# A change to a kernel

A Trainium2 kernel in Tile. Each change is traced through the code before it is run; then its result is given, and at the end why.

## The inputs

From the reference program:

~~~python
D_MODEL = 1024
BATCH = 1
SEQ = 2048
DEPTH = 1
GRID_W = 64
CTX_LEN = 256
N_MIXERS = 4
N_MOD = 6
EPS = 1e-6
FFN_HIDDEN = -(-8 * D_MODEL // (3 * 256)) * 256
GLA_HEADS = 4
GLA_QK = D_MODEL // 2
GLA_VD = D_MODEL
GLA_DK = GLA_QK // GLA_HEADS
GLA_DV = GLA_VD // GLA_HEADS
GLA_RANK = 16
GLA_GATE_NORM = 16.0
GLA_CHUNK = 64
GLA_IN = 2 * GLA_QK + GLA_VD + D_MODEL + 2 * GLA_RANK
HY_SHORT = 3
HY_BANDS = 16
HY_EMB = 1 + 2 * HY_BANDS
HY_FILTER_DIM = 64
HY_DECAY_TARGET = 1e-2
HY_FAST_DECAY = 0.3
HY_SLOW_DECAY = 1.5
ML_HEADS = 4
ML_INNER = 2 * D_MODEL
ML_DH = ML_INNER // ML_HEADS
ML_BLOCK = 4
ML_NBLOCKS = ML_INNER // ML_BLOCK
ML_CONV = 3
ML_CHUNK = 64
S5_GROUP = 16
S5_GROUPS = D_MODEL // S5_GROUP
S5_STATE = 64
S5_DT_MIN = 1e-3
S5_DT_MAX = 1e-1
N_GLA = (DEPTH + 3) // N_MIXERS
N_HY = (DEPTH + 2) // N_MIXERS
N_ML = (DEPTH + 1) // N_MIXERS
N_S5 = DEPTH // N_MIXERS
kernel_name = 'hybrid_gla_hyena_mlstm_s5_trunk'
~~~

The reference program's inputs, by name, type and shape:

~~~text
x: float32 [1, 2048, 1024]
c: float32 [1, 1024]
ctx: float32 [1, 256, 1024]
c_ctx: float32 [1024]
mod_w: float32 [1, 1024, 6144]
mod_b: float32 [1, 6144]
norm_g: float32 [1, 4, 1024]
ffn_w_in: float32 [1, 1024, 5632]
ffn_w_out: float32 [1, 2816, 1024]
gla_w_in: float32 [1, 1024, 3104]
gla_w_gate: float32 [1, 2, 16, 512]
gla_b_gate: float32 [1, 2, 512]
gla_norm_g: float32 [1, 256]
gla_w_out: float32 [1, 1024, 1024]
hy_w_in: float32 [0, 1024, 3072]
hy_conv_w: float32 [0, 3, 3072]
hy_conv_b: float32 [0, 3072]
hy_f_w1: float32 [0, 33, 64]
hy_f_b1: float32 [0, 64]
hy_f_w2: float32 [0, 64, 64]
hy_f_b2: float32 [0, 64]
hy_f_w3: float32 [0, 64, 2048]
hy_f_freq: float32 [0, 64]
hy_f_bias: float32 [0, 1024]
hy_w_out: float32 [0, 1024, 1024]
ml_w_in: float32 [0, 1024, 4096]
ml_conv_w: float32 [0, 3, 2048]
ml_conv_b: float32 [0, 2048]
ml_w_q: float32 [0, 512, 4, 4]
ml_w_k: float32 [0, 512, 4, 4]
ml_w_v: float32 [0, 512, 4, 4]
ml_w_gates: float32 [0, 2, 6144, 8]
ml_b_gates: float32 [0, 2, 8]
ml_norm_g: float32 [0, 2048]
ml_skip: float32 [0, 2048]
ml_w_out: float32 [0, 2048, 1024]
s5_lam_re: float32 [0, 2, 64, 64]
s5_lam_im: float32 [0, 2, 64, 64]
s5_log_dt: float32 [0, 2, 64]
s5_b_re: float32 [0, 64, 64, 16]
s5_b_im: float32 [0, 64, 64, 16]
s5_c_re: float32 [0, 64, 16, 64]
s5_c_im: float32 [0, 64, 16, 64]
s5_d: float32 [0, 1024]
s5_w_glu: float32 [0, 1024, 2048]
~~~

## The kernel

This version passes the check below. Parts that the changes do not touch are left out, as marked.

~~~python
from contextlib import ExitStack
import concourse.bass as bass
from concourse import mybir
from concourse.masks import make_identity
from concourse._compat import with_exitstack
F32 = mybir.dt.float32
F32R = mybir.dt.float32r
I32 = mybir.dt.int32
AF = mybir.ActivationFunctionType
ALU = mybir.AluOpType
PSUM = bass.MemoryType.PSUM
DRAM = bass.MemoryType.DRAM
D = 1024
S = 2048
SC = 256
F = 2816
H = 4
DK = 128
DV = 256
EPS = 1e-6
KT = D // 128
GT = 512
NG = S // GT
NC_ = S // 128
FT = F // 128
F_PARTS = ((0, 8), (8, 15), (15, 22))
@with_exitstack
def trunk(ctx, tc, x, cx, modw, cols, rows, consts, wqkr, wv, wglr, wgate, wout, w1, w2, out):
    nc = tc.nc
    sync = nc.sync
    st = nc.gpsimd
    cst = ctx.enter_context(tc.tile_pool(name="cst", bufs=1))
    dram = ctx.enter_context(tc.tile_pool(name="dram", bufs=1, space=DRAM))
    q_d = [dram.tile([H, 128, GT], F32, name=f"q_d{g}") for g in range(NG)]
    k_d = [dram.tile([H, 128, GT], F32, name=f"k_d{g}") for g in range(NG + 1)]
    v_d = [dram.tile([4, 128, D], F32, name=f"v_d{g}") for g in range(NG + 1)]
    r_d = [dram.tile([KT, 128, GT], F32, name=f"r_d{g}") for g in range(NG)]
    h2_d = [dram.tile([KT, 128, GT], F32, name=f"h2_d{g}") for g in range(NG)]
    l1_d = [dram.tile([128, D], F32, name=f"l1_d{c}") for c in range(NC_)]
    op_d = [dram.tile([128, D], F32, name=f"op_d{c}") for c in range(NC_)]
    ub_d = [dram.tile([128, D], F32, name=f"ub_d{c}") for c in range(NC_)]
    qb_d = [dram.tile([128, H, 128], F32, name=f"qb_d{c}") for c in range(NC_)]
    ident = cst.tile([128, 128], F32, name="ident")
    make_identity(nc, ident)
    col = cst.tile([128, 100], F32, name="col")
    sync.dma_start(out=col, in_=cols)
    nhalf = cst.tile([128, 4], F32, name="nhalf")
    nc.gpsimd.memset(nhalf, -0.5)
    mcol = cst.tile([128, 3, 3, KT], F32, name="mcol")
    A_d = [dram.tile([1, D], F32, name=f"A_d{j}") for j in range(2)]
    lnDb = cst.tile([128, NC_ + 2, H, 2], F32, name="lnDb")
    fb = cst.tile([128, NC_, H], F32, name="fb")
    Tb = cst.tile([128, H, DV], F32, name="Tb")
    def split(src, hi, lo, e_hi="act"):
        if e_hi == "act":
            nc.scalar.copy(out=hi, in_=src)
        else:
            nc.vector.tensor_copy(out=hi, in_=src)
        nc.vector.tensor_sub(out=lo, in0=src, in1=hi.bitcast(F32))
    def rstd_of(pool, ss, n, width, tag):
        m = pool.tile([128, n], F32, name="m" + tag, tag="m" + tag, bufs=3)
        nc.gpsimd.tensor_scalar(out=m, in0=ss, scalar1=1.0 / width, scalar2=EPS, op0=ALU.mult, op1=ALU.add)
        rs = pool.tile([128, n], F32, name="r" + tag, tag="r" + tag, bufs=3)
        nc.gpsimd.tensor_tensor(out=rs, in0=m, in1=nhalf[:, 0:n], op=ALU.pow)
        return rs
    def mm3(ps, ahi, alo, bhi, blo, start, stop):
        nc.tensor.matmul(out=ps, lhsT=ahi, rhs=bhi, start=start, stop=False)
        nc.tensor.matmul(out=ps, lhsT=ahi, rhs=blo, start=False, stop=False)
        nc.tensor.matmul(out=ps, lhsT=alo, rhs=bhi, start=False, stop=stop)
    def norm_tile(pool, src, rtag):
        junk = pool.tile([128, D], F32, name="xh", tag="xh", bufs=4)
        ss = pool.tile([128, 1], F32, name="ss", tag="ss", bufs=3)
        nc.scalar.activation(out=junk, in_=src, func=AF.Square, accum_out=ss)
        rs = rstd_of(pool, ss, 1, float(D), rtag)
        nc.vector.tensor_scalar_mul(out=junk, in0=src, scalar1=rs[:, 0:1])
        return junk
    def transp_mod(psp, ptag, nb, xhs, k, dst, sc, sh):
        n = len(xhs)
        tp = psp.tile([128, 512], F32, name="tp", tag=ptag, bufs=nb)
        for t in range(n):
            nc.tensor.transpose(out=tp[:, 128 * t:128 * t + 128], in_=xhs[t][:, 128 * k:128 * k + 128], identity=ident)
        nc.scalar.activation(out=dst, in_=tp[:, 0:128 * n], func=AF.Identity, scale=sc, bias=sh)
    p1 = ExitStack()
    c1 = p1.enter_context(tc.tile_pool(name="c1", bufs=1))
    hp = p1.enter_context(tc.tile_pool(name="hp", bufs=2))
    wp = p1.enter_context(tc.tile_pool(name="wp", bufs=2))
    def norm_rows(src, nt):
        xhs = []
        for t in range(nt):
            xt = hp.tile([128, D], F32, name="xt", tag="xt", bufs=2)
            sync.dma_start(out=xt, in_=src[128 * t:128 * t + 128, :])
            xhs.append(norm_tile(hp, xt, "a"))
        return xhs
    xh_ctx = norm_rows(cx, SC // 128)
    none16 = cst.tile([128, 16], F32, name="none16")
    nc.gpsimd.memset(none16, -1.0)
    silu = cst.tile([128, 2, KT], F32, name="silu")
# ... lines 98 to 100 left out
    nc.vector.tensor_scalar_add(out=sil, in0=sil, scalar1=1.0)
    nc.gpsimd.tensor_tensor(out=sil, in0=sil, in1=none16, op=ALU.pow)
    nc.vector.tensor_mul(out=sil, in0=sil, in1=col[:, 0:16])
    siluT = silu.rearrange("p a k -> p k a")
    with tc.tile_pool(name="pro", bufs=1) as pro, tc.tile_pool(name="prop", bufs=1, space=PSUM) as prop:
        pm = [prop.tile([128, 512], F32, name=f"pm{n}") for n in range(4)]
        for k in range(KT):
            mw = pro.tile([128, 2048], F32, name="mw", tag="mw", bufs=4)
            for n in range(2):
                sync.dma_start(out=mw[:, 1024 * n:1024 * n + 1024], in_=modw[128 * k:128 * k + 128, 1024 * n:1024 * n + 1024])
            for n in range(4):
                nc.tensor.matmul(out=pm[n][0:2, :], lhsT=siluT[:, k, :], rhs=mw[:, 512 * n:512 * n + 512],
                                 start=(k == 0), stop=(k == KT - 1))
        mrow = pro.tile([2, 2048], F32, name="mrow")
        for n in range(4):
            nc.vector.tensor_copy(out=mrow[:, 512 * n:512 * n + 512], in_=pm[n][0:2, :])
        pmc = prop.tile([128, 16, 2], F32, name="pmc")
        for n in range(16):
            nc.tensor.transpose(out=pmc[:, n, :], in_=mrow[:, 128 * n:128 * n + 128], identity=ident[0:2, 0:2])
        for a in range(2):
            nc.vector.tensor_add(out=mcol[:, a, 0, :], in0=pmc[:, 0:8, a], in1=col[:, 16:24])
            nc.vector.tensor_add(out=mcol[:, a, 1, :], in0=pmc[:, 8:16, a], in1=col[:, 24:32])
            nc.vector.scalar_tensor_tensor(out=mcol[:, a, 1, :], in0=mcol[:, a, 1, :], scalar=1.0, in1=col[:, 64:72],
                                           op0=ALU.add, op1=ALU.mult)
    gp = p1.enter_context(tc.tile_pool(name="gp", bufs=1, reuse_waits="tile"))
    ps1 = p1.enter_context(tc.tile_pool(name="ps1", bufs=1, space=PSUM, reuse_waits="tile"))
    mask = [c1.tile([128, 128], I32, name=f"mask{z}") for z in range(2)]
    Mz = [c1.tile([128, 130], F32R, name=f"Mz{z}") for z in range(2)]
    Tf = gp.tile([128, H, DV], F32, name="Tf")
    wgl_hi = c1.tile([128, KT, 128], F32R, name="wgl_hi")
    wgl_lo = c1.tile([128, KT, 128], F32R, name="wgl_lo")
    glrS = [c1.tile([128, GT], F32R, name=f"glrS{i}") for i in range(2)]
    wg = [c1.tile([128, 512], F32R, name=f"wg{z}") for z in range(2)]
    ones = c1.tile([128, 128], F32, name="ones")
    nc.gpsimd.memset(ones, 1.0)
    def load_consts():
        ctf = hp.tile([128, D], F32, name="ctf", tag="xh", bufs=4)
        sync.dma_start(out=ctf[:, 0:516], in_=consts)
        for z in range(2):
            nc.vector.tensor_copy(out=mask[z], in_=ctf[:, 128 * z:128 * z + 128])
            nc.vector.tensor_copy(out=Mz[z], in_=ctf[:, 256 + 130 * z:256 + 130 * z + 130])
        lo = wgl_lo.rearrange("p k m -> p (k m)")
        t0 = hp.tile([128, D], F32, name="t0", tag="xh", bufs=4)
        sync.dma_start(out=t0, in_=wglr)
        split(t0, wgl_hi.rearrange("p k m -> p (k m)"), lo)
        for i in range(2):
            nc.vector.tensor_copy(out=glrS[i].rearrange("p (a b) -> p a b", b=128),
                                  in_=ones.unsqueeze(1).to_broadcast([128, 4, 128]))
        for z in range(2):
            t1 = hp.tile([128, D], F32, name="t1", tag="xh", bufs=4)
            sync.dma_start(out=t1[:, 0:512], in_=wgate[z])
            nc.vector.tensor_copy(out=wg[z], in_=t1[:, 0:512])
            nc.vector.tensor_sub(out=t1[:, 0:512], in0=t1[:, 0:512], in1=wg[z].bitcast(F32))
            nc.vector.tensor_scalar_mul(out=t1[:, 0:512], in0=t1[:, 0:512], scalar1=col[:, 99:100])
            nc.vector.scalar_tensor_tensor(out=wg[z], in0=wg[z].bitcast(F32), scalar=col[:, 98:99], in1=t1[:, 0:512],
                                           op0=ALU.mult, op1=ALU.add)
    def make_h(xhs, nt, a):
        hi = [hp.tile([128, GT], F32R, name="hhi", tag="hhi", bufs=10) for k in range(KT)]
        lo = [hp.tile([128, GT], F32R, name="hlo", tag="hlo", bufs=10) for k in range(KT)]
        n = 128 * nt
        for k in range(KT):
            hf = hp.tile([128, GT], F32, name="hf", tag="hf", bufs=2)
            transp_mod(ps1, "tp", 2, xhs, k, hf[:, 0:n], mcol[:, a, 1, k:k + 1], mcol[:, a, 0, k:k + 1])
            split(hf[:, 0:n], hi[k][:, 0:n], lo[k][:, 0:n], "dve")
        return hi, lo
    def load_w(src, tag, wpool, width=1024):
        w = wpool.tile([128, width], F32, name="wf" + tag, tag="wf" + tag, bufs=2)
        sync.dma_start(out=w, in_=src)
        hi = wpool.tile([128, width], F32R, name="whi" + tag, tag="whi" + tag, bufs=3)
        lo = wpool.tile([128, width], F32R, name="wlo" + tag, tag="wlo" + tag, bufs=3)
        split(w, hi, lo)
        return hi, lo
    ev = [0]
    def evac(dst, src):
        ev[0] += 1
        if ev[0] % 2:
            nc.scalar.copy(out=dst, in_=src)
        else:
            nc.vector.tensor_copy(out=dst, in_=src)
    def col_proj(src, h, n, dst):
        whi, wlo = load_w(src, "", wp)
        ps = ps1.tile([128, 512], F32, name="pj", tag="pj", bufs=2)
        for k in range(KT):
            mm3(ps[:, 0:n], whi[:, 128 * k:128 * k + 128], wlo[:, 128 * k:128 * k + 128], h[0][k][:, 0:n], h[1][k][:, 0:n],
                k == 0, k == KT - 1)
        sb = hp.tile([128, GT], F32, name="stg", tag="stg", bufs=2)
        evac(sb[:, 0:n], ps[:, 0:n])
        st.dma_start(out=dst, in_=sb[:, 0:n])
    def proj_v(h, g, dq, tp, cache):
# ... lines 190 to 192 left out
        ps = ps1.tile([128, 2, 256], F32, name="pj", tag="pj", bufs=2)
# ... lines 194 to 200 left out
        sb = hp.tile([128, 2, 256], F32, name="stg", tag="stg", bufs=2)
# ... lines 202 to 204 left out
    def proj_glr(h, n, i):
        ps = ps1.tile([128, 512], F32, name="pj", tag="pj", bufs=2)
        for k in range(KT):
            mm3(ps[:, 0:n], wgl_hi[:, k, :], wgl_lo[:, k, :], h[0][k][:, 0:n], h[1][k][:, 0:n], k == 0, k == KT - 1)
        nc.vector.tensor_copy(out=glrS[i][0:96, 0:n], in_=ps[0:96, 0:n])
        nc.vector.tensor_sub(out=glrS[i][32:64, 0:n], in0=ps[32:64, 0:n], in1=glrS[i][32:64, 0:n].bitcast(F32))
    prev = {"lnDf": None}
    def gla_stages(g, i, c, first):
        is_ctx = g == NG
        gc = (NC_ + c) if is_ctx else 4 * g + c
        e = {}
        def gtile(shape, name):
            return ps1.tile(shape, F32, name=name, tag="ga", bufs=4)
        def s0():
            e["kc"] = gp.tile([128, H, 128], F32, name="kc", tag="kc", bufs=1)
            sync.dma_start(out=e["kc"], in_=k_d[g][:, :, 128 * c:128 * c + 128].rearrange("h p t -> p h t"))
            if not is_ctx:
                e["qc"] = gp.tile([128, H, 128], F32, name="qc", tag="qc", bufs=1)
                sync.dma_start(out=e["qc"], in_=q_d[g][:, :, 128 * c:128 * c + 128].rearrange("h p t -> p h t"))
            vc = gp.tile([128, D], F32, name="vc", tag="vc", bufs=1)
            sync.dma_start(out=vc, in_=v_d[g][c])
            e["g"] = []
            for z in range(2):
                pre = gtile([128, 512], "pre")
                nc.tensor.matmul(out=pre, lhsT=glrS[i][:, 128 * c:128 * c + 128], rhs=wg[z], start=True, stop=True)
                ab = gp.tile([128, 512], F32, name="ab", tag="ab", bufs=2)
# ... lines 231 to 234 left out
                ghi = gp.tile([128, 512], F32R, name="ghi", tag="ghi", bufs=2)
                glo = gp.tile([128, 512], F32R, name="glo", tag="glo", bufs=2)
                split(ab, ghi, glo, "dve")
                e["g"].append((ghi, glo))
            e["vhi"] = gp.tile([128, D], F32R, name="vhi", tag="vhi", bufs=1)
            e["vlo"] = gp.tile([128, D], F32R, name="vlo", tag="vlo", bufs=1)
            split(vc, e["vhi"], e["vlo"])
        def s1():
            e["ks"], e["qs"] = [], []
            for z in range(2):
                ghi, glo = e["g"][z]
                eq = gp.tile([128, H, 128], F32, name="eq", tag="eq", bufs=2) if not is_ctx else None
                ek = gp.tile([128, H, 128], F32, name="ek", tag="ek", bufs=2)
                lnD = gp.tile([128, H, 2], F32, name="lnDf", tag="lnDf", bufs=2) if z == 0 else lnDb[:, gc]
                last = 127 if z == 0 else 0
                for hh in range(2):
                    B = gtile([128, 2, 130], "B")
# ... lines 252 to 268 left out
                if z == 0:
                    if prev["lnDf"] is not None:
                        fz = gp.tile([128, H], F32, name="fz", tag="fz", bufs=2)
# ... lines 272 to 275 left out
        def s2():
            e["pm"] = []
            if not is_ctx:
                for z in range(2):
                    sc = gtile([128, H, 128], "sc")
                    for h in range(H):
                        nc.tensor.matmul(out=sc[:, h, :], lhsT=e["ks"][z][:, h, :], rhs=e["qs"][z][:, h, :], start=True, stop=True)
                    p = gp.tile([128, H, 128], F32, name=f"p{z}", tag=f"p{z}", bufs=1)
                    nc.vector.tensor_tensor(out=p.bitcast(I32), in0=sc.bitcast(I32),
                                            in1=mask[z].unsqueeze(1).to_broadcast([128, H, 128]), op=ALU.bitwise_and)
                    e["pm"].append(p)
            e["kt"] = []
            for z in range(2):
# ... lines 289 to 291 left out
                khi = gp.tile([128, H, 128], F32R, name="khi", tag="khi", bufs=2)
                klo = gp.tile([128, H, 128], F32R, name="klo", tag="klo", bufs=2)
                split(kt, khi, klo)
                e["kt"].append((khi, klo))
            if not is_ctx:
                nc.vector.tensor_add(out=e["pm"][0], in0=e["pm"][0], in1=e["pm"][1])
                e["phi"] = gp.tile([128, H, 128], F32R, name="phi", tag="phi", bufs=1)
                e["plo"] = gp.tile([128, H, 128], F32R, name="plo", tag="plo", bufs=1)
                split(e["pm"][0], e["phi"], e["plo"], "dve")
                e["qhi"] = gp.tile([128, H, 128], F32R, name="qhi", tag="qhi", bufs=1)
                e["qlo"] = gp.tile([128, H, 128], F32R, name="qlo", tag="qlo", bufs=1)
                split(e["qs"][0], e["qhi"], e["qlo"], "dve")
                e["shi"] = gp.tile([128, H, DV], F32R, name="shi", tag="shi", bufs=1)
                e["slo"] = gp.tile([128, H, DV], F32R, name="slo", tag="slo", bufs=1)
# ... lines 306 to 310 left out
        def s3():
            vhi, vlo = e["vhi"], e["vlo"]
            for z in range(2):
                khi, klo = e["kt"][z]
                if z == 1 and not (is_ctx and c == 0):
                    ub = gp.tile([128, H, DV], F32, name="ub", tag="ub", bufs=1)
                for hh in range(2):
                    U = gtile([128, 2, DV], "U")
# ... lines 319 to 335 left out
                if z == 1:
                    if is_ctx and c == 1:
                        fx = gp.tile([128, H], F32, name="fx", tag="fx", bufs=1)
# ... lines 339 to 347 left out
            osb = gp.tile([128, H, DV], F32, name="osb", tag="osb", bufs=1)
# ... lines 349 to 358 left out
    def proj_units(g, h, n):
        u = [lambda: proj_glr(h, n, 1 if g == NG else g % 2)]
        cache = {}
        for hd in range(H):
            u.append(lambda hd=hd: col_proj(wqkr[4 + hd], h, n, k_d[g][hd][:, 0:n]))
        for dq in range(4):
            for tp in range(n // 256):
                u.append(lambda dq=dq, tp=tp: proj_v(h, g, dq, tp, cache))
        if g != NG:
            for hd in range(H):
                u.append(lambda hd=hd: col_proj(wqkr[hd], h, n, q_d[g][hd]))
            for j in range(KT):
                u.append(lambda j=j: col_proj(wqkr[8 + j], h, GT, r_d[g][j]))
        return u
    def mod_units():
        mp = hp
        us = []
        st8 = {}
        def accum(sg, k0):
            if k0 == 0:
                st8[sg] = mp.tile([128, D], F32, name="acc", tag="xh", bufs=4)
            acc = st8[sg]
            for k in range(k0, k0 + 4):
                mw = mp.tile([128, D], F32, name="xt", tag="xt", bufs=2)
                sync.dma_start(out=mw, in_=modw[128 * k:128 * k + 128, D * sg:D * sg + D])
                if k == 0:
                    nc.vector.tensor_scalar_mul(out=acc, in0=mw, scalar1=silu[:, 0, 0:1])
                else:
                    nc.vector.scalar_tensor_tensor(out=acc, in0=mw, scalar=silu[:, 0, k:k + 1], in1=acc,
                                                   op0=ALU.mult, op1=ALU.add)
        def finish(sg):
            acc = st8[sg]
            if sg in (2, 5):
                j = 0 if sg == 2 else 1
                A = mp.tile([128, D], F32, name="A", tag="xh", bufs=4)
                b1 = mp.tile([128, D], F32, name="xt", tag="xt", bufs=2)
                sync.dma_start(out=b1, in_=rows[2 * j:2 * j + 1, :].to_broadcast([128, D]))
                for n in range(2):
                    ps = ps1.tile([128, 512], F32, name="pj", tag="pj", bufs=2)
                    nc.tensor.matmul(out=ps, lhsT=ones, rhs=acc[:, 512 * n:512 * n + 512], start=True, stop=True)
                    nc.vector.tensor_add(out=A[:, 512 * n:512 * n + 512], in0=ps, in1=b1[:, 512 * n:512 * n + 512])
                b2 = mp.tile([128, D], F32, name="xt", tag="xt", bufs=2)
                sync.dma_start(out=b2, in_=rows[2 * j + 1:2 * j + 2, :].to_broadcast([128, D]))
                nc.vector.tensor_mul(out=A, in0=A, in1=b2)
                st.dma_start(out=A_d[j], in_=A[0:1, :])
            else:
                ps = ps1.tile([128, KT, 2], F32, name="pj", tag="pj", bufs=2)
                for k in range(KT):
                    nc.tensor.matmul(out=ps[:, k, :], lhsT=acc[:, 128 * k:128 * k + 128], rhs=ones[:, 0:2], start=True, stop=True)
                nc.vector.tensor_add(out=mcol[:, 2, sg - 3, :], in0=ps[:, :, 0], in1=col[:, 16 + 8 * sg:24 + 8 * sg])
                if sg == 4:
                    nc.vector.scalar_tensor_tensor(out=mcol[:, 2, 1, :], in0=mcol[:, 2, 1, :], scalar=1.0,
                                                   in1=col[:, 80:88], op0=ALU.add, op1=ALU.mult)
        for sg in (2, 3, 4, 5):
            for k0 in (0, 4):
                us.append(lambda sg=sg, k0=k0: accum(sg, k0))
            us.append(lambda sg=sg: finish(sg))
        return us
    load_consts()
    h = make_h(xh_ctx, SC // 128, 1)
# ... lines 419 to 425 left out
    for g in range(NG):
        h = hn[0]
        pu = proj_units(g, h, GT)
        nq = 17
        extra = {}
        xh_n = []
        if g + 1 < NG:
            for t in range(4):
                extra[18 + t] = lambda t=t: xh_n.extend(norm_rows(x[GT * (g + 1) + 128 * t:GT * (g + 1) + 128 * t + 128, :], 1))
        mu = mod_units() if g == 1 else []
        wait = 0
        for i, u in enumerate(pu):
            u()
            if i + 1 == nq:
# ... lines 440 to 462 left out
    fbf = fb.rearrange("p c h -> p (c h)")
    nc.scalar.activation(out=fbf, in_=fbf, func=AF.Exp)
    p1.close()
    p2 = ExitStack()
    c2 = p2.enter_context(tc.tile_pool(name="c2", bufs=1, reuse_waits="tile"))
    sp = p2.enter_context(tc.tile_pool(name="sp", bufs=2, reuse_waits="tile"))
    ps2 = p2.enter_context(tc.tile_pool(name="ps2", bufs=1, space=PSUM, reuse_waits="tile"))
    wo_hi = c2.tile([128, KT, D], F32R, name="wo_hi")
    wo_lo = c2.tile([128, KT, D], F32R, name="wo_lo")
    A2 = c2.tile([128, D], F32, name="A2")
    sync.dma_start(out=A2, in_=A_d[0].to_broadcast([128, D]))
    def load_wo():
        for k in range(KT):
            w = sp.tile([128, D], F32, name="wof", tag="xt2", bufs=2)
            sync.dma_start(out=w, in_=wout[128 * k:128 * k + 128, :])
            split(w, wo_hi[:, k, :], wo_lo[:, k, :])
    def back(gc):
        e = {}
        def b0():
            ub = sp.tile([128, H, DV], F32, name="ub2", tag="ub2", bufs=2)
            sync.dma_start(out=ub.rearrange("p h v -> p (h v)"), in_=ub_d[gc])
            qb = sp.tile([128, H, 128], F32, name="qb2", tag="qb2", bufs=2)
            sync.dma_start(out=qb, in_=qb_d[gc])
            op = sp.tile([128, H, DV], F32, name="op2", tag="op2", bufs=3)
            sync.dma_start(out=op.rearrange("p h v -> p (h v)"), in_=op_d[gc])
            rt = sp.tile([128, KT, 128], F32, name="rt", tag="rt", bufs=3)
            sync.dma_start(out=rt, in_=r_d[gc // 4][:, :, 128 * (gc % 4):128 * (gc % 4) + 128].rearrange("k p t -> p k t"))
            e["op"], e["rt"] = op, rt
            shi = sp.tile([128, H, DV], F32R, name="shi2", tag="shi2", bufs=2)
            slo = sp.tile([128, H, DV], F32R, name="slo2", tag="slo2", bufs=2)
# ... lines 493 to 500 left out
            qhi = sp.tile([128, H, 128], F32R, name="qhi2", tag="qhi2", bufs=2)
            qlo = sp.tile([128, H, 128], F32R, name="qlo2", tag="qlo2", bufs=2)
            split(qb, qhi, qlo)
            e["q"], e["s"] = (qhi, qlo), (shi, slo)
        def b1():
            (qhi, qlo), (shi, slo), op = e["q"], e["s"], e["op"]
            ss = sp.tile([128, H], F32, name="ssh", tag="ssh", bufs=3)
            on = sp.tile([128, H, DV], F32, name="on", tag="on", bufs=2)
            for hh in range(2):
                o = ps2.tile([128, 2, DV], F32, name="o2", tag="pa", bufs=4)
                for h2 in range(2):
                    h = 2 * hh + h2
                    mm3(o[:, h2, :], qhi[:, h, :], qlo[:, h, :], shi[:, h, :], slo[:, h, :], True, True)
                hs = slice(2 * hh, 2 * hh + 2)
                nc.vector.tensor_add(out=op[:, hs, :], in0=o, in1=op[:, hs, :])
                for h2 in range(2):
                    h = 2 * hh + h2
                    nc.scalar.activation(out=on[:, h, :], in_=op[:, h, :], func=AF.Square, accum_out=ss[:, h:h + 1])
            rs = rstd_of(sp, ss, H, float(DV), "h")
            for h in range(H):
                nc.vector.tensor_scalar_mul(out=on[:, h, :], in0=op[:, h, :], scalar1=rs[:, h:h + 1])
            nc.scalar.activation(out=e["rt"], in_=e["rt"], func=AF.Silu)
            e["on"] = on
        def b2():
            on, rt = e["on"], e["rt"]
            ohi = sp.tile([128, KT, 128], F32R, name="ohi", tag="ohi", bufs=2)
            olo = sp.tile([128, KT, 128], F32R, name="olo", tag="olo", bufs=2)
            for kh in range(2):
                tp = ps2.tile([128, 4, 128], F32, name="tp2", tag="pa", bufs=4)
                for k4 in range(4):
                    k = 4 * kh + k4
                    nc.tensor.transpose(out=tp[:, k4, :], in_=on[:, k // 2, 128 * (k % 2):128 * (k % 2) + 128], identity=ident)
                ks = slice(4 * kh, 4 * kh + 4)
                for j in range(2):
                    nc.vector.scalar_tensor_tensor(out=rt[:, 4 * kh + j:4 * kh + 4:2, :], in0=tp[:, j:4:2, :],
                                                   scalar=col[:, 96 + j:97 + j], in1=rt[:, 4 * kh + j:4 * kh + 4:2, :],
                                                   op0=ALU.mult, op1=ALU.mult)
                split(rt[:, ks, :], ohi[:, ks, :], olo[:, ks, :])
            e["o"] = (ohi, olo)
        def b3(xhs):
            ohi, olo = e["o"]
            xt = sp.tile([128, D], F32, name="xt2", tag="xt2", bufs=2)
            sync.dma_start(out=xt, in_=x[128 * gc:128 * gc + 128, :])
            y = sp.tile([128, D], F32, name="y2", tag="y2", bufs=2)
            ss2 = sp.tile([128, 2], F32, name="ss2", tag="ss2", bufs=2)
            pys = []
            for n in range(2):
                ns = slice(512 * n, 512 * n + 512)
                py = ps2.tile([128, 512], F32, name="py", tag="py", bufs=4)
                for k in range(KT):
                    mm3(py, ohi[:, k, :], olo[:, k, :], wo_hi[:, k, ns], wo_lo[:, k, ns], k == 0, k == KT - 1)
                nc.scalar.activation(out=y[:, ns], in_=py, func=AF.Square, accum_out=ss2[:, n:n + 1])
                pys.append(py)
            sst = sp.tile([128, 1], F32, name="sst", tag="sst", bufs=2)
            nc.gpsimd.tensor_tensor(out=sst, in0=ss2[:, 0:1], in1=ss2[:, 1:2], op=ALU.add)
            rs = rstd_of(sp, sst, 1, float(D), "y")
            for n in range(2):
                ns = slice(512 * n, 512 * n + 512)
                nc.vector.scalar_tensor_tensor(out=y[:, ns], in0=pys[n], scalar=rs[:, 0:1], in1=A2[:, ns],
                                               op0=ALU.mult, op1=ALU.mult)
            nc.gpsimd.tensor_tensor(out=y, in0=y, in1=xt, op=ALU.add)
            st.dma_start(out=l1_d[gc], in_=y)
            xhs.append(norm_tile(sp, y, "b"))
        return [b0, b1, b2, b3]
    def h2_units(g, xhs):
        def one(k):
            hf = sp.tile([128, GT], F32, name="hf2", tag="hf2", bufs=2)
            transp_mod(ps2, "pa", 4, xhs, k, hf, mcol[:, 2, 1, k:k + 1], mcol[:, 2, 0, k:k + 1])
            st.dma_start(out=h2_d[g][k], in_=hf)
        return [lambda k=k: one(k) for k in range(KT)]
    order = list(range(NC_ - 1, -1, -1))
    bk = [back(gc) for gc in order]
    bk[0][0]()
    load_wo()
    bk[0][1]()
    bk[1][0]()
    bk[0][2]()
    bk[1][1]()
    pend = []
    xhs = {g: [] for g in range(NG)}
    for i, gc in enumerate(order):
        if i + 2 < NC_:
            bk[i + 2][0]()
        bk[i][3](xhs[gc // 4])
        for _ in range(4):
            if pend:
                pend.pop(0)()
        if i + 1 < NC_:
            bk[i + 1][2]()
        if i + 2 < NC_:
            bk[i + 2][1]()
        if gc % 4 == 0:
            pend += h2_units(gc // 4, xhs[gc // 4][::-1])
    for f in pend:
        f()
    p2.close()
    p3 = ExitStack()
    h3 = p3.enter_context(tc.tile_pool(name="h3", bufs=2, reuse_waits="tile"))
    w3 = p3.enter_context(tc.tile_pool(name="w3", bufs=2, reuse_waits="tile"))
    a3 = p3.enter_context(tc.tile_pool(name="a3", bufs=1, reuse_waits="tile"))
    ps3 = p3.enter_context(tc.tile_pool(name="ps3", bufs=1, space=PSUM, reuse_waits="tile"))
    def load_h2(g):
        hi = h3.tile([128, KT, GT], F32R, name="h2hi", tag="h2hi", bufs=2)
        lo = h3.tile([128, KT, GT], F32R, name="h2lo", tag="h2lo", bufs=2)
        for k in range(KT):
            hf = h3.tile([128, GT], F32, name="h2f", tag="h2f", bufs=2)
            sync.dma_start(out=hf, in_=h2_d[g][k])
            split(hf, hi[:, k, :], lo[:, k, :], "dve")
        return hi, lo
    def ffn_group(g, h2):
        y = [a3.tile([128, D], F32, name="y3", tag="y3", bufs=5) for t in range(4)]
        for pi, (f0, f1) in enumerate(F_PARTS):
            acts = []
            for f in range(f0, f1):
                pg = ps3.tile([128, 512], F32, name="pg", tag="pg", bufs=2)
                pu = ps3.tile([128, 512], F32, name="pu", tag="pu", bufs=2)
                for j, ps in enumerate((pg, pu)):
                    whi, wlo = load_w(w1[2 * f + j], "", w3)
                    for k in range(KT):
                        ks = slice(128 * k, 128 * k + 128)
                        mm3(ps, whi[:, ks], wlo[:, ks], h2[0][:, k, :], h2[1][:, k, :], k == 0, k == KT - 1)
                alo = a3.tile([128, GT], F32R, name="alo", tag="alo", bufs=10)
                sg = a3.tile([128, GT], F32, name="sg", tag="sg", bufs=2)
                nc.scalar.activation(out=sg, in_=pg, func=AF.Silu)
                nc.vector.tensor_mul(out=sg, in0=sg, in1=pu)
                ahi = a3.tile([128, GT], F32R, name="ahi", tag="ahi", bufs=10)
                split(sg, ahi, alo)
                acts.append((ahi, alo))
            for n in range(2):
                ns = slice(512 * n, 512 * n + 512)
                po = [ps3.tile([128, 512], F32, name="po", tag="po", bufs=4) for t in range(4)]
                for j, f in enumerate(range(f0, f1)):
                    whi, wlo = load_w(w2[n, f], "b", w3, 512)
                    for t in range(4):
                        ts = slice(128 * t, 128 * t + 128)
                        mm3(po[t], acts[j][0][:, ts], acts[j][1][:, ts], whi, wlo, f == f0, f == f1 - 1)
                for t in range(4):
                    if pi == 0:
                        nc.scalar.copy(out=y[t][:, ns], in_=po[t])
                    else:
                        nc.vector.tensor_add(out=y[t][:, ns], in0=y[t][:, ns], in1=po[t])
        for t in range(4):
            gc = 4 * g + t
            l1 = a3.tile([128, D], F32, name="l13", tag="l13", bufs=2)
            sync.dma_start(out=l1, in_=l1_d[gc])
            ot = a3.tile([128, D], F32, name="ot", tag="ot", bufs=2)
            ss = a3.tile([128, 1], F32, name="ss3", tag="ss3", bufs=2)
            nc.scalar.activation(out=ot, in_=y[t], func=AF.Square, accum_out=ss)
            rs = rstd_of(a3, ss, 1, float(D), "z")
            nc.vector.scalar_tensor_tensor(out=ot, in0=y[t], scalar=rs[:, 0:1], in1=A5, op0=ALU.mult, op1=ALU.mult)
            nc.vector.tensor_add(out=ot, in0=ot, in1=l1)
            st.dma_start(out=out[128 * gc:128 * gc + 128, :], in_=ot)
    A5 = h3.tile([128, D], F32, name="A5", tag="A5", bufs=1)
    sync.dma_start(out=A5, in_=A_d[1].to_broadcast([128, D]))
    h2n = load_h2(NG - 1)
    for g in range(NG - 1, -1, -1):
# ... lines 657 to 661 left out
_ORDER = ["x", "cx", "modw", "cols", "rows", "consts", "wqkr", "wv", "wglr", "wgate", "wout", "w1", "w2"]
# ... lines 663 to 680 left out
    tp = t[:, None]
# ... lines 682 to 690 left out
    def colp(m):
        n = m.shape[1] // 128
        return m.reshape(8, 128, n, 128).transpose(2, 1, 0, 3).reshape(n, 128, 1024)
# ... lines 694 to 710 left out
def kernel(**inputs):
# ... lines 712 to 718 left out
    args = [nc.dram_tensor(n, arrays[n].shape, mybir.dt.from_np(arrays[n].dtype), kind="ExternalInput").ap()
            for n in _ORDER]
    args.append(nc.dram_tensor("out_0_dram", (S, D), F32, kind="ExternalOutput").ap())
# ... lines 722 to 726 left out
~~~

## The check

Each version is built for the chip and then run in the instruction-level simulator with its race detector on. The run must end, and the outputs must be finite and agree with the reference within bounds. A version can fail by a data race, a semaphore race, a deadlock, NaN or inf, wrong values, a read of memory that it has not written, or a refusal by the build. The simulator fills memory that was never written with NaN and refuses most reads of bytes that still belong to an earlier tile. Tile gives a tile its slot at its first write; tiles of one tag take their slots in the order in which the code first writes them, while other ready work may be reordered; a deadlock over slots is found when the kernel is built. The race detector takes semaphore waits and drains, with what follows from them, as order. Queue order serves between TensorE's matmuls and transposes, except in the row-tile case below; on another engine it does not order a compute instruction's write after an earlier compute instruction's read, whatever the distance. It also counts as data races, when nothing orders them, two engines on one PSUM bank and 32-partition quadrant, reads included; two matmuls from different row tiles of one tiling mode into one bank and quadrant; and two Pool instructions in which different Q7 cores both read or both write the same 16 partitions, the cores being counted from each operand's start partition. A wait on an engine's compute instruction covers its earlier compute instructions. Most reads of SBUF or PSUM bytes last written under another tensor's name are refused, padding included.

## Change 1, to the kernel above

~~~diff
--- before.py
+++ after.py
@@ -44,6 +44,8 @@
     make_identity(nc, ident)
     col = cst.tile([128, 100], F32, name="col")
     sync.dma_start(out=col, in_=cols)
+    ones = cst.tile([128, 128], F32, name="ones")
+    nc.gpsimd.memset(ones, 1.0)
     nhalf = cst.tile([128, 4], F32, name="nhalf")
     nc.gpsimd.memset(nhalf, -0.5)
     mcol = cst.tile([128, 3, 3, KT], F32, name="mcol")
@@ -103,23 +105,35 @@
     nc.vector.tensor_mul(out=sil, in0=sil, in1=col[:, 0:16])
     siluT = silu.rearrange("p a k -> p k a")
     with tc.tile_pool(name="pro", bufs=1) as pro, tc.tile_pool(name="prop", bufs=1, space=PSUM) as prop:
-        pm = [prop.tile([128, 512], F32, name=f"pm{n}") for n in range(4)]
+        pm = [prop.tile([128, 512], F32, name=f"pm{n}") for n in range(3)]
+        macc = [pro.tile([128, 512], F32, name=f"macc{a}") for a in range(2)]
         for k in range(KT):
             mw = pro.tile([128, 2048], F32, name="mw", tag="mw", bufs=4)
             for n in range(2):
                 sync.dma_start(out=mw[:, 1024 * n:1024 * n + 1024], in_=modw[128 * k:128 * k + 128, 1024 * n:1024 * n + 1024])
-            for n in range(4):
+            for n in range(3):
                 nc.tensor.matmul(out=pm[n][0:2, :], lhsT=siluT[:, k, :], rhs=mw[:, 512 * n:512 * n + 512],
                                  start=(k == 0), stop=(k == KT - 1))
-        mrow = pro.tile([2, 2048], F32, name="mrow")
-        for n in range(4):
-            nc.vector.tensor_copy(out=mrow[:, 512 * n:512 * n + 512], in_=pm[n][0:2, :])
+            for a in range(2):
+                if k == 0:
+                    nc.vector.tensor_scalar_mul(out=macc[a], in0=mw[:, 1536:2048], scalar1=silu[:, a, 0:1])
+                else:
+                    nc.vector.scalar_tensor_tensor(out=macc[a], in0=mw[:, 1536:2048], scalar=silu[:, a, k:k + 1], in1=macc[a],
+                                                   op0=ALU.mult, op1=ALU.add)
+        mrow = pro.tile([2, 1536], F32, name="mrow")
+        for n in range(3):
+            nc.scalar.copy(out=mrow[:, 512 * n:512 * n + 512], in_=pm[n][0:2, :])
         pmc = prop.tile([128, 16, 2], F32, name="pmc")
-        for n in range(16):
+        pmd = prop.tile([128, 2, 4, 2], F32, name="pmd")
+        for n in range(12):
             nc.tensor.transpose(out=pmc[:, n, :], in_=mrow[:, 128 * n:128 * n + 128], identity=ident[0:2, 0:2])
         for a in range(2):
+            for n in range(4):
+                nc.tensor.matmul(out=pmd[:, a, n, :], lhsT=macc[a][:, 128 * n:128 * n + 128], rhs=ones[:, 0:2], start=True, stop=True)
+        for a in range(2):
             nc.vector.tensor_add(out=mcol[:, a, 0, :], in0=pmc[:, 0:8, a], in1=col[:, 16:24])
-            nc.vector.tensor_add(out=mcol[:, a, 1, :], in0=pmc[:, 8:16, a], in1=col[:, 24:32])
+            nc.vector.tensor_add(out=mcol[:, a, 1, 0:4], in0=pmc[:, 8:12, a], in1=col[:, 24:28])
+            nc.vector.tensor_add(out=mcol[:, a, 1, 4:8], in0=pmd[:, a, :, 0], in1=col[:, 28:32])
             nc.vector.scalar_tensor_tensor(out=mcol[:, a, 1, :], in0=mcol[:, a, 1, :], scalar=1.0, in1=col[:, 64:72],
                                            op0=ALU.add, op1=ALU.mult)
     gp = p1.enter_context(tc.tile_pool(name="gp", bufs=1, reuse_waits="tile"))
@@ -131,8 +145,6 @@
     wgl_lo = c1.tile([128, KT, 128], F32R, name="wgl_lo")
     glrS = [c1.tile([128, GT], F32R, name=f"glrS{i}") for i in range(2)]
     wg = [c1.tile([128, 512], F32R, name=f"wg{z}") for z in range(2)]
-    ones = c1.tile([128, 128], F32, name="ones")
-    nc.gpsimd.memset(ones, 1.0)
     def load_consts():
         ctf = hp.tile([128, D], F32, name="ctf", tag="xh", bufs=4)
         sync.dma_start(out=ctf[:, 0:516], in_=consts)
@@ -164,10 +176,11 @@
             split(hf[:, 0:n], hi[k][:, 0:n], lo[k][:, 0:n], "dve")
         return hi, lo
     def load_w(src, tag, wpool, width=1024):
+        nb = 5 if tag else 3
         w = wpool.tile([128, width], F32, name="wf" + tag, tag="wf" + tag, bufs=2)
         sync.dma_start(out=w, in_=src)
-        hi = wpool.tile([128, width], F32R, name="whi" + tag, tag="whi" + tag, bufs=3)
-        lo = wpool.tile([128, width], F32R, name="wlo" + tag, tag="wlo" + tag, bufs=3)
+        hi = wpool.tile([128, width], F32R, name="whi" + tag, tag="whi" + tag, bufs=nb)
+        lo = wpool.tile([128, width], F32R, name="wlo" + tag, tag="wlo" + tag, bufs=nb)
         split(w, hi, lo)
         return hi, lo
     ev = [0]
@@ -280,7 +293,7 @@
                     sc = gtile([128, H, 128], "sc")
                     for h in range(H):
                         nc.tensor.matmul(out=sc[:, h, :], lhsT=e["ks"][z][:, h, :], rhs=e["qs"][z][:, h, :], start=True, stop=True)
-                    p = gp.tile([128, H, 128], F32, name=f"p{z}", tag=f"p{z}", bufs=1)
+                    p = gp.tile([128, H, 128], F32, name=f"p{z}", tag="ab", bufs=2)
                     nc.vector.tensor_tensor(out=p.bitcast(I32), in0=sc.bitcast(I32),
                                             in1=mask[z].unsqueeze(1).to_broadcast([128, H, 128]), op=ALU.bitwise_and)
                     e["pm"].append(p)
@@ -376,9 +389,9 @@
         st8 = {}
         def accum(sg, k0):
             if k0 == 0:
-                st8[sg] = mp.tile([128, D], F32, name="acc", tag="xh", bufs=4)
+                st8[sg] = mp.tile([128, D], F32, name="acc", tag="acc", bufs=1)
             acc = st8[sg]
-            for k in range(k0, k0 + 4):
+            for k in range(k0, k0 + 1):
                 mw = mp.tile([128, D], F32, name="xt", tag="xt", bufs=2)
                 sync.dma_start(out=mw, in_=modw[128 * k:128 * k + 128, D * sg:D * sg + D])
                 if k == 0:
@@ -390,17 +403,16 @@
             acc = st8[sg]
             if sg in (2, 5):
                 j = 0 if sg == 2 else 1
-                A = mp.tile([128, D], F32, name="A", tag="xh", bufs=4)
                 b1 = mp.tile([128, D], F32, name="xt", tag="xt", bufs=2)
                 sync.dma_start(out=b1, in_=rows[2 * j:2 * j + 1, :].to_broadcast([128, D]))
                 for n in range(2):
                     ps = ps1.tile([128, 512], F32, name="pj", tag="pj", bufs=2)
                     nc.tensor.matmul(out=ps, lhsT=ones, rhs=acc[:, 512 * n:512 * n + 512], start=True, stop=True)
-                    nc.vector.tensor_add(out=A[:, 512 * n:512 * n + 512], in0=ps, in1=b1[:, 512 * n:512 * n + 512])
+                    nc.vector.tensor_add(out=b1[:, 512 * n:512 * n + 512], in0=ps, in1=b1[:, 512 * n:512 * n + 512])
                 b2 = mp.tile([128, D], F32, name="xt", tag="xt", bufs=2)
                 sync.dma_start(out=b2, in_=rows[2 * j + 1:2 * j + 2, :].to_broadcast([128, D]))
-                nc.vector.tensor_mul(out=A, in0=A, in1=b2)
-                st.dma_start(out=A_d[j], in_=A[0:1, :])
+                nc.vector.tensor_mul(out=b1, in0=b1, in1=b2)
+                st.dma_start(out=A_d[j], in_=b1[0:1, :])
             else:
                 ps = ps1.tile([128, KT, 2], F32, name="pj", tag="pj", bufs=2)
                 for k in range(KT):
@@ -410,7 +422,7 @@
                     nc.vector.scalar_tensor_tensor(out=mcol[:, 2, 1, :], in0=mcol[:, 2, 1, :], scalar=1.0,
                                                    in1=col[:, 80:88], op0=ALU.add, op1=ALU.mult)
         for sg in (2, 3, 4, 5):
-            for k0 in (0, 4):
+            for k0 in range(KT):
                 us.append(lambda sg=sg, k0=k0: accum(sg, k0))
             us.append(lambda sg=sg: finish(sg))
         return us
@@ -423,6 +435,7 @@
     for c in range(2):
         stages += gla_stages(NG, 1, c, c == 0)
     gaps = (2, 1, 2, 1)
+    mu = []
     for g in range(NG):
         h = hn[0]
         pu = proj_units(g, h, GT)
@@ -432,7 +445,8 @@
         if g + 1 < NG:
             for t in range(4):
                 extra[18 + t] = lambda t=t: xh_n.extend(norm_rows(x[GT * (g + 1) + 128 * t:GT * (g + 1) + 128 * t + 128, :], 1))
-        mu = mod_units() if g == 1 else []
+        if g == 1:
+            mu = mod_units()
         wait = 0
         for i, u in enumerate(pu):
             u()
@@ -464,8 +478,9 @@
     nc.scalar.activation(out=fbf, in_=fbf, func=AF.Exp)
     p1.close()
     p2 = ExitStack()
+    sp = p2.enter_context(tc.tile_pool(name="sp", bufs=2, reuse_waits="tile"))
     c2 = p2.enter_context(tc.tile_pool(name="c2", bufs=1, reuse_waits="tile"))
-    sp = p2.enter_context(tc.tile_pool(name="sp", bufs=2, reuse_waits="tile"))
+    sq = p2.enter_context(tc.tile_pool(name="sq", bufs=2, reuse_waits="tile"))
     ps2 = p2.enter_context(tc.tile_pool(name="ps2", bufs=1, space=PSUM, reuse_waits="tile"))
     wo_hi = c2.tile([128, KT, D], F32R, name="wo_hi")
     wo_lo = c2.tile([128, KT, D], F32R, name="wo_lo")
@@ -473,7 +488,7 @@
     sync.dma_start(out=A2, in_=A_d[0].to_broadcast([128, D]))
     def load_wo():
         for k in range(KT):
-            w = sp.tile([128, D], F32, name="wof", tag="xt2", bufs=2)
+            w = sq.tile([128, D], F32, name="wof", tag="xt2", bufs=2)
             sync.dma_start(out=w, in_=wout[128 * k:128 * k + 128, :])
             split(w, wo_hi[:, k, :], wo_lo[:, k, :])
     def back(gc):
@@ -505,7 +520,7 @@
         def b1():
             (qhi, qlo), (shi, slo), op = e["q"], e["s"], e["op"]
             ss = sp.tile([128, H], F32, name="ssh", tag="ssh", bufs=3)
-            on = sp.tile([128, H, DV], F32, name="on", tag="on", bufs=2)
+            on = sq.tile([128, H, DV], F32, name="on", tag="on", bufs=2)
             for hh in range(2):
                 o = ps2.tile([128, 2, DV], F32, name="o2", tag="pa", bufs=4)
                 for h2 in range(2):
@@ -523,8 +538,8 @@
             e["on"] = on
         def b2():
             on, rt = e["on"], e["rt"]
-            ohi = sp.tile([128, KT, 128], F32R, name="ohi", tag="ohi", bufs=2)
-            olo = sp.tile([128, KT, 128], F32R, name="olo", tag="olo", bufs=2)
+            ohi = sq.tile([128, KT, 128], F32R, name="ohi", tag="ohi", bufs=2)
+            olo = sq.tile([128, KT, 128], F32R, name="olo", tag="olo", bufs=2)
             for kh in range(2):
                 tp = ps2.tile([128, 4, 128], F32, name="tp2", tag="pa", bufs=4)
                 for k4 in range(4):
@@ -537,20 +552,22 @@
                                                    op0=ALU.mult, op1=ALU.mult)
                 split(rt[:, ks, :], ohi[:, ks, :], olo[:, ks, :])
             e["o"] = (ohi, olo)
-        def b3(xhs):
+        def b3(n):
             ohi, olo = e["o"]
-            xt = sp.tile([128, D], F32, name="xt2", tag="xt2", bufs=2)
+            if n == 0:
+                e["y"] = sq.tile([128, D], F32, name="y2", tag="y2", bufs=2)
+                e["ss2"] = sp.tile([128, 2], F32, name="ss2", tag="ss2", bufs=2)
+                e["py"] = []
+            ns = slice(512 * n, 512 * n + 512)
+            py = ps2.tile([128, 512], F32, name="py", tag="py", bufs=4)
+            for k in range(KT):
+                mm3(py, ohi[:, k, :], olo[:, k, :], wo_hi[:, k, ns], wo_lo[:, k, ns], k == 0, k == KT - 1)
+            nc.scalar.activation(out=e["y"][:, ns], in_=py, func=AF.Square, accum_out=e["ss2"][:, n:n + 1])
+            e["py"].append(py)
+        def b4(xhs):
+            y, ss2, pys = e["y"], e["ss2"], e["py"]
+            xt = sq.tile([128, D], F32, name="xt2", tag="xt2", bufs=2)
             sync.dma_start(out=xt, in_=x[128 * gc:128 * gc + 128, :])
-            y = sp.tile([128, D], F32, name="y2", tag="y2", bufs=2)
-            ss2 = sp.tile([128, 2], F32, name="ss2", tag="ss2", bufs=2)
-            pys = []
-            for n in range(2):
-                ns = slice(512 * n, 512 * n + 512)
-                py = ps2.tile([128, 512], F32, name="py", tag="py", bufs=4)
-                for k in range(KT):
-                    mm3(py, ohi[:, k, :], olo[:, k, :], wo_hi[:, k, ns], wo_lo[:, k, ns], k == 0, k == KT - 1)
-                nc.scalar.activation(out=y[:, ns], in_=py, func=AF.Square, accum_out=ss2[:, n:n + 1])
-                pys.append(py)
             sst = sp.tile([128, 1], F32, name="sst", tag="sst", bufs=2)
             nc.gpsimd.tensor_tensor(out=sst, in0=ss2[:, 0:1], in1=ss2[:, 1:2], op=ALU.add)
             rs = rstd_of(sp, sst, 1, float(D), "y")
@@ -560,55 +577,59 @@
                                                op0=ALU.mult, op1=ALU.mult)
             nc.gpsimd.tensor_tensor(out=y, in0=y, in1=xt, op=ALU.add)
             st.dma_start(out=l1_d[gc], in_=y)
-            xhs.append(norm_tile(sp, y, "b"))
-        return [b0, b1, b2, b3]
+            xhs.append(norm_tile(sq, y, "b"))
+        return [b0, b1, b2, b3, b4]
     def h2_units(g, xhs):
         def one(k):
-            hf = sp.tile([128, GT], F32, name="hf2", tag="hf2", bufs=2)
+            hf = sq.tile([128, GT], F32, name="hf2", tag="hf2", bufs=2)
             transp_mod(ps2, "pa", 4, xhs, k, hf, mcol[:, 2, 1, k:k + 1], mcol[:, 2, 0, k:k + 1])
             st.dma_start(out=h2_d[g][k], in_=hf)
         return [lambda k=k: one(k) for k in range(KT)]
     order = list(range(NC_ - 1, -1, -1))
     bk = [back(gc) for gc in order]
     bk[0][0]()
-    load_wo()
     bk[0][1]()
     bk[1][0]()
     bk[0][2]()
     bk[1][1]()
+    load_wo()
+    bk[2][0]()
     pend = []
     xhs = {g: [] for g in range(NG)}
     for i, gc in enumerate(order):
-        if i + 2 < NC_:
-            bk[i + 2][0]()
-        bk[i][3](xhs[gc // 4])
-        for _ in range(4):
-            if pend:
-                pend.pop(0)()
+        bk[i][3](0)
         if i + 1 < NC_:
             bk[i + 1][2]()
         if i + 2 < NC_:
             bk[i + 2][1]()
+        bk[i][3](1)
+        if i + 3 < NC_:
+            bk[i + 3][0]()
+        for _ in range(4):
+            if pend:
+                pend.pop(0)()
+        bk[i][4](xhs[gc // 4])
         if gc % 4 == 0:
             pend += h2_units(gc // 4, xhs[gc // 4][::-1])
     for f in pend:
         f()
     p2.close()
     p3 = ExitStack()
+    w3 = p3.enter_context(tc.tile_pool(name="w3", bufs=2, reuse_waits="tile"))
     h3 = p3.enter_context(tc.tile_pool(name="h3", bufs=2, reuse_waits="tile"))
-    w3 = p3.enter_context(tc.tile_pool(name="w3", bufs=2, reuse_waits="tile"))
+    w4 = p3.enter_context(tc.tile_pool(name="w4", bufs=2, reuse_waits="tile"))
     a3 = p3.enter_context(tc.tile_pool(name="a3", bufs=1, reuse_waits="tile"))
     ps3 = p3.enter_context(tc.tile_pool(name="ps3", bufs=1, space=PSUM, reuse_waits="tile"))
     def load_h2(g):
-        hi = h3.tile([128, KT, GT], F32R, name="h2hi", tag="h2hi", bufs=2)
-        lo = h3.tile([128, KT, GT], F32R, name="h2lo", tag="h2lo", bufs=2)
+        hl = h3.tile([128, KT, 2, GT], F32R, name="h2hl", tag="h2hl", bufs=2)
         for k in range(KT):
-            hf = h3.tile([128, GT], F32, name="h2f", tag="h2f", bufs=2)
+            hf = w3.tile([128, GT], F32, name="h2f", tag="h2f", bufs=2)
             sync.dma_start(out=hf, in_=h2_d[g][k])
-            split(hf, hi[:, k, :], lo[:, k, :], "dve")
-        return hi, lo
+            split(hf, hl[:, k, 0, :], hl[:, k, 1, :], "dve")
+        return hl[:, :, 0, :], hl[:, :, 1, :]
     def ffn_group(g, h2):
-        y = [a3.tile([128, D], F32, name="y3", tag="y3", bufs=5) for t in range(4)]
+        y = [a3.tile([128, D], F32, name="y3", tag="y3", bufs=4) for t in range(4)]
+        ss = {}
         for pi, (f0, f1) in enumerate(F_PARTS):
             acts = []
             for f in range(f0, f1):
@@ -619,37 +640,51 @@
                     for k in range(KT):
                         ks = slice(128 * k, 128 * k + 128)
                         mm3(ps, whi[:, ks], wlo[:, ks], h2[0][:, k, :], h2[1][:, k, :], k == 0, k == KT - 1)
-                alo = a3.tile([128, GT], F32R, name="alo", tag="alo", bufs=10)
+                alo = a3.tile([128, GT], F32R, name="alo", tag="alo", bufs=9)
                 sg = a3.tile([128, GT], F32, name="sg", tag="sg", bufs=2)
                 nc.scalar.activation(out=sg, in_=pg, func=AF.Silu)
                 nc.vector.tensor_mul(out=sg, in0=sg, in1=pu)
-                ahi = a3.tile([128, GT], F32R, name="ahi", tag="ahi", bufs=10)
+                ahi = a3.tile([128, GT], F32R, name="ahi", tag="ahi", bufs=9)
                 split(sg, ahi, alo)
                 acts.append((ahi, alo))
+            last = pi == len(F_PARTS) - 1
+            fs = list(range(f0, f1))
             for n in range(2):
                 ns = slice(512 * n, 512 * n + 512)
                 po = [ps3.tile([128, 512], F32, name="po", tag="po", bufs=4) for t in range(4)]
-                for j, f in enumerate(range(f0, f1)):
-                    whi, wlo = load_w(w2[n, f], "b", w3, 512)
+                def mm_out(f, t, w):
+                    ts = slice(128 * t, 128 * t + 128)
+                    a = acts[f - f0]
+                    mm3(po[t], a[0][:, ts], a[1][:, ts], w[0], w[1], f == f0, f == f1 - 1)
+                nt = 4
+                for f in fs[:-nt]:
+                    w = load_w(w2[n, f], "b", w4, 512)
                     for t in range(4):
-                        ts = slice(128 * t, 128 * t + 128)
-                        mm3(po[t], acts[j][0][:, ts], acts[j][1][:, ts], whi, wlo, f == f0, f == f1 - 1)
+                        mm_out(f, t, w)
+                ws = [load_w(w2[n, f], "b", w4, 512) for f in fs[-nt:]]
                 for t in range(4):
+                    for f, w in zip(fs[-nt:], ws):
+                        mm_out(f, t, w)
                     if pi == 0:
                         nc.scalar.copy(out=y[t][:, ns], in_=po[t])
                     else:
                         nc.vector.tensor_add(out=y[t][:, ns], in0=y[t][:, ns], in1=po[t])
-        for t in range(4):
-            gc = 4 * g + t
-            l1 = a3.tile([128, D], F32, name="l13", tag="l13", bufs=2)
-            sync.dma_start(out=l1, in_=l1_d[gc])
-            ot = a3.tile([128, D], F32, name="ot", tag="ot", bufs=2)
-            ss = a3.tile([128, 1], F32, name="ss3", tag="ss3", bufs=2)
-            nc.scalar.activation(out=ot, in_=y[t], func=AF.Square, accum_out=ss)
-            rs = rstd_of(a3, ss, 1, float(D), "z")
-            nc.vector.scalar_tensor_tensor(out=ot, in0=y[t], scalar=rs[:, 0:1], in1=A5, op0=ALU.mult, op1=ALU.mult)
-            nc.vector.tensor_add(out=ot, in0=ot, in1=l1)
-            st.dma_start(out=out[128 * gc:128 * gc + 128, :], in_=ot)
+                    if last:
+                        if n == 0:
+                            ss[t] = a3.tile([128, 3], F32, name="ss3", tag="ss3", bufs=5)
+                        junk = a3.tile([128, GT], F32, name="junk", tag="sg", bufs=2)
+                        nc.scalar.activation(out=junk, in_=y[t][:, ns], func=AF.Square, accum_out=ss[t][:, n:n + 1])
+                        nc.vector.tensor_mul(out=y[t][:, ns], in0=y[t][:, ns], in1=A5[:, ns])
+                        if n == 1:
+                            gc = 4 * g + t
+                            l1 = a3.tile([128, D], F32, name="l13", tag="l13", bufs=2)
+                            sync.dma_start(out=l1, in_=l1_d[gc])
+                            nc.gpsimd.tensor_tensor(out=ss[t][:, 2:3], in0=ss[t][:, 0:1], in1=ss[t][:, 1:2], op=ALU.add)
+                            rs = rstd_of(a3, ss[t][:, 2:3], 1, float(D), "z")
+                            ot = a3.tile([128, D], F32, name="ot", tag="ot", bufs=2)
+                            nc.vector.scalar_tensor_tensor(out=ot, in0=y[t], scalar=rs[:, 0:1], in1=l1,
+                                                           op0=ALU.mult, op1=ALU.add)
+                            st.dma_start(out=out[128 * gc:128 * gc + 128, :], in_=ot)
     A5 = h3.tile([128, D], F32, name="A5", tag="A5", bufs=1)
     sync.dma_start(out=A5, in_=A_d[1].to_broadcast([128, D]))
     h2n = load_h2(NG - 1)
~~~

### Trace

1. Hunks in diff order.
   - `ones` moves from `c1` to `cst`.
   - Prologue: three `pm` banks instead of four, new `macc` tiles in `pro`, `mrow` [2,1536], new PSUM tile `pmd`.
   - `load_w`: five `whi`/`wlo` slots when `tag` is set.
   - `p0`/`p1` take tag `ab`.
   - `accum`: own tag `acc`, one k per unit; `finish` drops `A` and works in `b1`.
   - `mu` outlives its group.
   - p2: `sp`/`c2`/`sq` pools, `b3` split into `b3(n)` and `b4`, new stage order.
   - p3: pools `w3`/`h3`/`w4`/`a3`, merged `h2hl`, `y3` 4 slots, `alo`/`ahi` 9, blocked output matmuls, final norm fused into the last part.

2. Prologue values. Do columns 1536..2047 get the same number by the new route? `macc[a][p,j]` sums `silu[p,a,k]*mw_k[p,1536+j]` over k=0..7, with k=0 written by `tensor_scalar_mul`. The matmul with `lhsT=macc[a][:, 128n:128n+128]` and `rhs=ones[:, 0:2]` sums over p, giving index 1536+128n+m at `pmd[m,a,n,:]`. That is old transpose index 12+n, hence `mcol[:, a, 1, 4+n]` with `col[:, 28+n]`. The diff adds `pmd[:, a, :, 0]` to `col[:, 28:32]` into 4:8, so the values agree.

3. Prologue reads and banks. `pmc[:, 12:16]` is now never written; reads are `0:8` and `8:12`, so nothing unwritten is read. Banks: pm0–2, pmc, pmd make five. The K=2 transposes go to pmc and the K=128 matmuls to pmd, which are separate banks because PSUM tiles are padded to a bank. Eight matmuls with `start=True` share pmd; the Trainium skill's PSUM page states that `first_mm` clears bits and not data, and each group is a single matmul in its own columns, so earlier results stay. `ones` is memset ahead of the read. ScalarE reads PSUM legally; DVE has one PSUM input per add.

4. `ab` sharing. Could `p0`/`p1` and the two `ab` tiles block each other? `ab` is last read by `split(ab, ghi, glo, "dve")` inside s0. In s2, p0 and p1 take the two slots; p1 ends at the `tensor_add`, p0 at `split(e["pm"][0], ...)`, both in s2. All are 2048 bytes, and p is wholly written by the AND. No tile is held across another stage's allocation of this tag.

5. `mod_units`. k0 runs 0..7 and each unit does one k; `k0 == 0` makes the tile and k==0 writes it first. One `acc` slot: `finish(2)` reads acc before `accum(3,0)` is traced, so the slot frees. In `finish`, b1 and b2 occupy both `xt` slots; b2's frees at the multiply and b1's at the A_d store, which depends on nothing later. The in-place `b1` add and multiply name the same elements. There are 4*9=36 units instead of 12, and `mu` is no longer reset at g=2,3. The popping lines (440–462) are left out, so whether every unit is issued before p1 closes cannot be read; twelve per group over g=1..3 would be exactly 36.

6. p1 space: `acc` +4096, p0/p1 −4096, `ones` moved between live pools. Net zero.

7. p2 order. Preloop: b0(0), b1(0), b0(1), b2(0), b1(1), load_wo, b0(2). Trip i=0: b3(0,0), b2(1), b1(2), b3(0,1), b0(3), b4(0). Every stage finds its predecessor: b1(2) has b0(2), b2(1) has b1(1). Middle i=7: b2(8) after b1(8) from i=6, b0(10). Last i=15: only b3 and b4; the last units follow after the loop. `wo_hi` is loaded before b3(0).

8. p2 slots. `ohi` (2): i is live while b2(i+1) takes the other; i−1 ended at b3(i−1,1). `on` (2): on(i+1) ends at b2(i+1) before b1(i+2). `rt` (3) at b0(i+3): only i+2 is live. `py` (4): two per trip, ended in b4(i). `pa` 4 plus `py` 4 is eight banks.

9. `xh` has four slots in `sq`. At i=4 the order is units 0–3, then `norm_tile` in b4(4) wants a fifth tile, while units 4–7 at i=5 still read the first four. Is this a cycle? That write waits; b3(5,0), b2(6), b1(7), b3(5,1), b0(8) and units 4–7 need, among others, `y2`'s second slot, `py`, `pa`, `hf2` and old `xh`, and nothing they need comes from norm_tile(4). `py(4)` is freed by the multiply before it. Other ready work may pass, so units 4–7 run and free the slots. No cycle.

10. p3 slots. With parts of 8, 7, 7, acts need 8 of 9 slots. Tag `whib`: four `ws` live out of 5; prefix weights end in code before. `po[t]` is first written in order t=0..3 in the prefix loop (4 or 3 values of f). Start falls on f0 and stop on f1−1 for each t, so accumulation is intact, one bank each. `pg` 2 + `pu` 2 + `po` 4 is eight banks. `y3` with 4: y[t] of the old group ends at the `ot` instruction, traced before the next group's first write. `ss3` 5 holds four live.

11. Fused norm. Square reads y after its final add and before `y *= A5`; the write-after-read is ordered by Tile. `ss[t]` columns 0 and 1 are written at n=0 and n=1, column 2 by Pool, then rstd. `ot = y*A5*rs + l1` matches the old formula. Junk is written and never read. Pool operands all start at partition 0 in SBUF.

12. `load_h2` returns `hl[:, :, 0, :]` and `hl[:, :, 1, :]`; indexing `[:, k, :]` gives 512 contiguous elements, wholly written by the two halves of split.

13. p3 space in bytes. w3: 8192+12288+12288+4096=36864. h3: 65536+4096=69632. w4: 4096+10240+10240=24576. a3: 16384+18432+18432+4096+8192+8192=73728. Sum 204800, the same as before the change (73728+49152+81920). Smalls padded to 32: ss3 160, mz 96, rz 96. cst: 512+416+32+288+576+256+4096+512=6688. Total 211840 against 224 KiB − 16 KiB, about 208 KiB: about 1,000 bytes spare. p2: about 188 KiB of listed tiles plus cst; growth is 512 bytes.

14. Weighing. No certain fault was found. Residual doubts are the unseen pops of `mu`, which decide whether A_d[1] and `mcol[:, 2]` get written, and the thin p3 space margin. The riskiest access is the `xh` write in b4 ahead of units 4–7, closed by those units, and the work they follow, needing nothing from norm_tile(4). The forecast is a pass.

Verdict before the run: it passes the check (chance of passing: 82 in 100).

### Result

The version passed the check.

## Why change 1 passed

A near version deadlocked:

~~~text
DeadlockException: Deadlock detected!
Tile xh_4370 (needed by I-4372, InstActivation from kernel.py::75) is waiting for a slot of tag 'xh' (without tag= or offset=, a tile's tag is its name) of pool 'hp' (bufs=4); all of that tag's slots are held by acc_4232, xh_4121, xh_4224, xh_4323.
Tile xt_5125 (needed by I-5126, InstDMACopy from kernel.py::396) is waiting for a slot of tag 'xt' (without tag= or offset=, a tile's tag is its name) of pool 'hp' (bufs=2); all of that tag's slots are held by xt_4368, xt_5057.
[cut]
~~~

From that version to this one (the hunks that bear on the fault; 6 others are left out):

~~~diff
--- before.py
+++ after.py
@@ -390,5 +390,5 @@
         def accum(sg, k0):
             if k0 == 0:
-                st8[sg] = mp.tile([128, D], F32, name="acc", tag="xh", bufs=4)
+                st8[sg] = mp.tile([128, D], F32, name="acc", tag="acc", bufs=1)
             acc = st8[sg]
             for k in range(k0, k0 + 1):
@@ -404,5 +404,4 @@
             if sg in (2, 5):
                 j = 0 if sg == 2 else 1
-                A = mp.tile([128, D], F32, name="A", tag="xh", bufs=4)
                 b1 = mp.tile([128, D], F32, name="xt", tag="xt", bufs=2)
                 sync.dma_start(out=b1, in_=rows[2 * j:2 * j + 1, :].to_broadcast([128, D]))
@@ -410,9 +409,9 @@
                     ps = ps1.tile([128, 512], F32, name="pj", tag="pj", bufs=2)
                     nc.tensor.matmul(out=ps, lhsT=ones, rhs=acc[:, 512 * n:512 * n + 512], start=True, stop=True)
-                    nc.vector.tensor_add(out=A[:, 512 * n:512 * n + 512], in0=ps, in1=b1[:, 512 * n:512 * n + 512])
+                    nc.vector.tensor_add(out=b1[:, 512 * n:512 * n + 512], in0=ps, in1=b1[:, 512 * n:512 * n + 512])
                 b2 = mp.tile([128, D], F32, name="xt", tag="xt", bufs=2)
                 sync.dma_start(out=b2, in_=rows[2 * j + 1:2 * j + 2, :].to_broadcast([128, D]))
-                nc.vector.tensor_mul(out=A, in0=A, in1=b2)
-                st.dma_start(out=A_d[j], in_=A[0:1, :])
+                nc.vector.tensor_mul(out=b1, in0=b1, in1=b2)
+                st.dma_start(out=A_d[j], in_=b1[0:1, :])
             else:
                 ps = ps1.tile([128, KT, 2], F32, name="pj", tag="pj", bufs=2)
~~~

The place most easily broken is the four-slot `xh` tag in `hp`. For a next group, `norm_rows` writes four `xh` tiles, all held until `make_h` transposes them. With `st8[sg]` also tagged `xh`, that makes five tiles for four slots, and one k per unit stretches the accumulator across nine units.

The near run shows exactly that: `xh_4370` waits while `acc_4232`, `xh_4121`, `xh_4224` and `xh_4323` hold all slots. The accumulator is released only by `finish`, after later `mw` loads. An `mw` load, `xt_5125`, waits while `xt_4368` and `xt_5057` hold `xt`; `xt_4368` is likely the input of the blocked norm. What keeps `xt_5057` is not in the message, which is cut.

Here `tag="acc", bufs=1` takes the accumulator out of `xh`, and removing `A` takes out the other `mod_units` tenant. Norm tiles then never wait on `mod_units` for an `xh` slot. The deciding rule is in the message: a tile waits for a slot of its own tag.

The kernel before the change also had `acc` in `xh`. Its two accumulation units per `sg` kept it live for three units, not nine, which likely protected it; the popping lines are left out. The deadlock gives no program, so nothing reaches a chip.

The trace in hindsight. The forecast was right. Step 5 decided most of it: one `acc` slot, released by `finish` before the next accumulation, and `b1` used in place. It did not ask what `acc` in `xh` would do to the four norm tiles, which is the risk the near run exposes; step 9 examined only the p2 pool's `xh`. Recounted: 36 units, five prologue banks, eight p3 banks, 204800 bytes of listed p3 tiles and 211840 in all, about 1,000 spare. Steps 5 and 14 left the `mu` pops open because those lines are left out; the pass settles that the outputs came out right and that p3 fits the build. The simulator's pass settles nothing about the chip.

To carry over. When a change spreads an accumulator over more units, count every tile that can be live in its tag during that longer life, including tiles of other helpers that share the tag, against its `bufs`.
